# A change to a kernel

A Trainium2 kernel in Tile. Each change is traced through the code before it is run; then its result is given, and at the end why.

## The inputs

From the reference program:

~~~python
D_MODEL = 1024
BATCH = 1
SEQ = 128
DEPTH = 1
DEC_BATCH = 1
DEC_SEQ = 512
PAST_LEN = 128
GRID_W = 64
NA_HEADS = 8
HEAD_DIM = 64
NA_WIDTH = NA_HEADS * HEAD_DIM
WIN_R = 8
WIN_C = 16
ROPE_BASE = 10000.0
DN_HEADS = 8
DN_DK = 64
DN_DV = 64
DN_QK_WIDTH = DN_HEADS * DN_DK
DN_V_WIDTH = DN_HEADS * DN_DV
DN_CONV_CH = 2 * DN_QK_WIDTH + DN_V_WIDTH
CONV_W = 5
CHUNK = 64
D_FF = 4 * D_MODEL
N_MOD = 6
EPS = 1e-6
NEG_INF = -1e30
IN_SIZES = (NA_WIDTH, NA_WIDTH, NA_WIDTH, DN_CONV_CH, 2 * DN_HEADS, 2 * DN_HEADS, DN_V_WIDTH, D_MODEL, D_MODEL)
IN_COLS = 3 * NA_WIDTH + DN_CONV_CH + 4 * DN_HEADS + DN_V_WIDTH + 2 * D_MODEL
kernel_name = 'neighbourhood_deltanet_flow_step'
_drawn_inputs = setup_inputs
def setup_inputs(seed: int = 0) -> dict:
    key = jax.random.key(seed)
    ks = jax.random.split(key, 24)
    f32 = jnp.float32
    def nrm(k, shape, s):
        return jax.random.normal(k, shape, f32) * s
    dt = jnp.exp(jax.random.uniform(ks[16], (DEPTH, 2, DN_HEADS), f32, math.log(1e-3), math.log(1e-1)))
    return {
        'x_prompt': nrm(ks[0], (BATCH, SEQ, D_MODEL), 1.0),
        'x_sample': nrm(ks[1], (DEC_BATCH, DEC_SEQ, D_MODEL), 1.0),
        'c': nrm(ks[2], (DEC_BATCH, D_MODEL), 1.0),
        'cache_na_k': nrm(ks[3], (DEC_BATCH, DEPTH, NA_HEADS, PAST_LEN, HEAD_DIM), 1.0),
        'cache_na_v': nrm(ks[4], (DEC_BATCH, DEPTH, NA_HEADS, PAST_LEN, HEAD_DIM), 1.0),
        'state_delta': nrm(ks[5], (DEC_BATCH, DEPTH, 2, DN_HEADS, DN_DK, DN_DV), DN_DK ** -0.5),
        'c_ctx': nrm(ks[6], (D_MODEL,), 1.0),
        'w_ada': nrm(ks[7], (DEPTH, D_MODEL, N_MOD * D_MODEL), 0.5 * D_MODEL ** -0.5),
        'b_ada': nrm(ks[8], (DEPTH, N_MOD * D_MODEL), 0.02),
        'norm_pre1': 1.0 + nrm(ks[9], (DEPTH, D_MODEL), 0.05),
        'norm_post1': 1.0 + nrm(ks[10], (DEPTH, D_MODEL), 0.05),
        'norm_pre2': 1.0 + nrm(ks[11], (DEPTH, D_MODEL), 0.05),
        'norm_post2': 1.0 + nrm(ks[12], (DEPTH, D_MODEL), 0.05),
        'w_in': nrm(ks[13], (DEPTH, D_MODEL, IN_COLS), D_MODEL ** -0.5),
        'conv_w': nrm(ks[14], (DEPTH, CONV_W, DN_CONV_CH), CONV_W ** -0.5),
        'a_log': jnp.log(jax.random.uniform(ks[15], (DEPTH, 2, DN_HEADS), f32, 1.0, 16.0)),
        'dt_bias': dt + jnp.log(-jnp.expm1(-dt)),
        'dn_norm': 1.0 + nrm(ks[17], (DEPTH, DN_DV), 0.05),
        'na_rpb': nrm(ks[18], (DEPTH, NA_HEADS, 2 * WIN_R - 1, 2 * WIN_C - 1), 0.02),
        'w_ao': nrm(ks[19], (DEPTH, NA_WIDTH, D_MODEL), NA_WIDTH ** -0.5),
        'w_do': nrm(ks[20], (DEPTH, DN_V_WIDTH, D_MODEL), DN_V_WIDTH ** -0.5),
        'w_out': nrm(ks[21], (DEPTH, D_MODEL, D_MODEL), D_MODEL ** -0.5),
        'w_ff1': nrm(ks[22], (DEPTH, D_MODEL, D_FF), D_MODEL ** -0.5),
        'w_ff2': nrm(ks[23], (DEPTH, D_FF, D_MODEL), D_FF ** -0.5),
    }
def setup_inputs(seed=0):
    import zlib
    import numpy as np
    out = dict(_drawn_inputs(seed))
    spreads = {}
    factors = {'norm_post1': 3.523,
     'norm_pre2': 3.638,
     'norm_post2': 4.072,
     'dn_norm': 3.936,
     'na_rpb': 200.0,
     'cache_na_k': 2.699}
    for name, (base, spread) in spreads.items():
        noise = np.random.default_rng([zlib.crc32(name.encode()), seed]).standard_normal(out[name].shape)
        drawn = base * np.exp(spread * noise) if base else spread * noise
        out[name] = __import__('jax').numpy.asarray(drawn.astype(out[name].dtype))
    for name, factor in factors.items():
        out[name] = (out[name] * factor).astype(out[name].dtype)
    return out
~~~

## The kernel

This version passes the check below. Parts that the changes do not touch are left out, as marked.

~~~python
from contextlib import ExitStack
import numpy as np
import concourse.bass as bass
import concourse.tile as tile
from concourse import mybir
from concourse._compat import with_exitstack
F32 = mybir.dt.float32
F32R = mybir.dt.float32r
BF16 = mybir.dt.bfloat16
I32 = mybir.dt.int32
AF = mybir.ActivationFunctionType
ALU = mybir.AluOpType
AX = mybir.AxisListType
PSUM = bass.MemoryType.PSUM
P = 128
# ... lines 16 to 18 left out
HP = 4
EPS = 1e-6
NEG = -1e30
TILES = [(0, 128), (128, 128), (256, 128), (384, 128), (512, 128)]
HALVES = [(0, 320), (320, 320)]
FILL = ("qv", "vqmqmqmqmqmqmqmgmgagagagagagagaggagggggg")
PAIRS = [(0, 0), (1, 4), (2, 3), (3, 2), (4, 1)]
_CW = {}
def _const_arrays():
    p = np.arange(128)
    loc = p % 64
    same = (p[:, None] // 64) == (p[None, :] // 64)
    f64 = np.arange(64)
# ... lines 32 to 40 stand in the diff
            ("blk2", ((p[:, None] % 32) // 16) == np.arange(2)[None, :]),
            ("s16", (p[:, None] % 16) < np.arange(16)[None, :]),
            ("i16", (p[:, None] % 16) == np.arange(16)[None, :]),
            ("sel", (p[:, None] % 32) == np.arange(2)[None, :]),
        ],
        [
            ("m_gt", same & (p[:, None] > p[None, :])),
            ("m_ge", same & (p[:, None] >= p[None, :])),
            ("m_lt", same & (p[:, None] < p[None, :])),
            ("m_le", same & (p[:, None] <= p[None, :])),
# ... lines 51 to 56 stand in the diff
    for i, parts in enumerate(packs):
        off = 0
        out = []
        for n, a in parts:
            a = np.asarray(a, np.float32)
            _CW[n] = (i, off, a.shape[1])
            off += a.shape[1]
            out.append(a)
        res.append(np.ascontiguousarray(np.concatenate(out, 1)))
    return res
_CONST = _const_arrays()
def _rope_tables():
    nf = 16
    inv = np.float32(10000.0) ** (-np.arange(nf, dtype=np.float32) / np.float32(nf))
    pos = np.arange(512)
    cos = np.zeros((64, 512), np.float32)
    sin = np.zeros((64, 512), np.float32)
    for half, pp in ((0, pos // 64), (1, pos % 64)):
# ... lines 75 to 80 left out
    return np.concatenate([np.tile(cos, (2, 1)), np.tile(sin, (2, 1))], 1).astype(np.float32)
@with_exitstack
def body(ctx: ExitStack, tc: tile.TileContext, I, O, dbg=None):
    nc = tc.nc
    dbg = dbg or {}
    V, S, G, PE = nc.vector, nc.scalar, nc.gpsimd, nc.tensor
    def dump(name, ap):
        if name in dbg:
            nc.sync.dma_start(dbg[name], ap)
    cpool = ctx.enter_context(tc.tile_pool(name="cpool", bufs=1))
    wpool = ctx.enter_context(tc.tile_pool(name="wpool", bufs=4))
    pp = ctx.enter_context(tc.tile_pool(name="pp", bufs=2, space=PSUM))
    def ps_mm():
        return pp.tile([P, 512], F32, tag="mm", name="ps_mm", bufs=2)
    def ps_tp():
        return pp.tile([P, 512], F32, tag="tp", name="ps_tp", bufs=2)
    def ps_tb():
        return pp.tile([P, 512], F32, tag="tb", name="ps_tb", bufs=1)
    tcnt = [0]
    def ps_t3():
        tcnt[0] += 1
        return ps_tp() if tcnt[0] % 3 else ps_tb()
    def ps_st(i):
        return pp.tile([P, 512], F32, tag=f"st{i}", name=f"ps_st{i}", bufs=1)
    cst = [cpool.tile([P, _CONST[0].shape[1]], F32, tag="cst", name="cst"), None]
    nc.scalar.dma_start(cst[0], I["consts0"])
    def C(n):
        i, o, w = _CW[n]
        return cst[i][:, o : o + w]
# ... lines 110 to 114 left out
        V.tensor_scalar(i, x.bitcast(I32), 1, None, op0=ALU.logical_shift_right)
# ... lines 116 to 128 left out
        raw = pool[0].tile([P, 1024], F32, tag=tag, name="raw", bufs=pool[1])
# ... lines 130 to 132 left out
    def split(raw, kt, n, pool=None, eng=V):
        pool = pool or wpool
        hi = pool.tile([P, 1024], F32R, tag="whi", name="whi")
        lo = pool.tile([P, 1024], F32R, tag="wlo", name="wlo")
        S.copy(hi, raw)
        eng.tensor_tensor(lo, raw, hi.bitcast(F32), op=ALU.subtract)
# ... lines 139 to 160 left out
    with tc.tile_pool(name="small0", bufs=1) as sp0:
# ... lines 162 to 166 left out
        S.activation(th0, c2, AF.Tanh, scale=0.5)
        V.memset(csl, 0.0)
        V.scalar_tensor_tensor(th0, th0, 1.0, c2, op0=ALU.add, op1=ALU.mult)
        V.tensor_scalar(csl[:, :, 0:2], th0.rearrange("p (k r) -> p k r", r=2), 0.5, None, op0=ALU.mult)
    def ada_rows(c, pool):
        raws = [load_raw(I["w_ada"][c, :, i * 1024 : i * 1024 + 1024], tag=t).rearrange("p (k n) -> p k n", k=4)
                for i, t in enumerate(("whi", "wlo") if pool is gp else ("raw", "raw"))]
        ps = ps_mm()
# ... lines 175 to 179 left out
        S.copy(rows, ps[:, :256])
        return rows
    def ada_cols(rows, kk, dst, bcol, nsel, pool):
        pc = ps_mm()
        for i in range(2):
            PE.matmul(pc[:, 2 * i : 2 * i + 2], rows[:, i * 128 : i * 128 + 128], C("sel"), start=True, stop=True)
        V.tensor_scalar(dst[:, 0, kk], pc[:, 0:2], b_ada[:, bcol + kk : bcol + kk + 1], None, op0=ALU.add)
        t = pool.tile([P, 2], F32, tag="adat", name="adat", bufs=2)
        V.tensor_scalar(t, pc[:, 2:4], b_ada[:, bcol + 8 + kk : bcol + 9 + kk], 1.0, op0=ALU.add, op1=ALU.add)
        V.tensor_scalar(dst[:, 1, kk], t, npre[:, nsel * 8 + kk : nsel * 8 + kk + 1], None, op0=ALU.mult)
    def ada_gate(rows, which, j, pool):
        pc = ps_mm()
        PE.matmul(pc[:2, :256], C("sel"), rows, start=True, stop=True)
        gb, gn = [pool.tile([2, 256], F32, tag="gth", name="gbn", bufs=3) for i in range(2)]
        for i, x in enumerate((gb, gn)):
            nc.sync.dma_start(x, I["gate_c"][which, j, i])
        V.tensor_tensor(gb, gb, pc[:2, :256], op=ALU.add)
        V.tensor_tensor(gb, gb, gn, op=ALU.mult)
        nc.sync.dma_start(g_d[which, :, j * 256 : j * 256 + 256], gb)
    def gate_bcast(which, pool):
        gB = pool.tile([P, 2, D], F32, tag="gB", name="gB", bufs=1)
        for r in range(2):
            nc.scalar.dma_start(gB[:, r], g_d[which, r : r + 1, :].to_broadcast([P, D]))
        return gB
    hctx = ExitStack()
    hpool = hctx.enter_context(tc.tile_pool(name="hpool", bufs=1))
    hhi = hpool.tile([P, KT, T], F32R, tag="hhi", name="hhi")
    hlo = hpool.tile([P, KT, T], F32R, tag="hlo", name="hlo")
    gctx = ExitStack()
    gp = gctx.enter_context(tc.tile_pool(name="gp", bufs=3, side="right", reuse_waits="tile"))
    rctx = ExitStack()
    tk = rctx.enter_context(tc.tile_pool(name="tk", bufs=1))
    ba = tk.tile([P, 5, 32], F32, tag="ba", name="ba")
    kqS = tk.tile([P, 2, HP, 644], F32, tag="kqS", name="kqS")
# ... lines 214 to 233 stand in the diff
    with tc.tile_pool(name="xp", bufs=1, side="right") as xp:
        xh = [kqS.rearrange("p i a c -> p (i a c)")[:, i * 2560 : i * 2560 + 2560].rearrange("p (t c) -> p t c", t=5)
              for i in range(2)]
        xTs = [y.rearrange("p t c -> p (t c)").rearrange("p (k c) -> p k c", k=4) for y in (vt, kt)]
        xT = [y[:, k] for y in xTs for k in range(4)]
        rawp[:] = [xp, 6]
        with tc.manual_schedule(engines={mybir.EngineType.SP}):
            for t in range(5):
                for i in range(2):
                    nc.sync.dma_start(xh[i][:, t], I["x"][t, :, i * 512 : i * 512 + 512])
            ss = xp.tile([P, 5, 2], F32, tag="ss", name="ss")
            for a, b in ((0, 2), (2, 4), (4, 5)):
# ... lines 246 to 253 left out
                for t in range(a, b):
                    for i in range(2):
# ... lines 256 to 259 left out
                        (S.copy if i == 0 else V.tensor_copy)(xTs[i][:, :, t * 128 : t * 128 + 128], ps.rearrange("p (k c) -> p k c", k=4))
            zps = [ps_st(0), ps_st(1), ps_st(2), ps_tp(), ps_tp()]
            zw = [None] * 4
            AHEAD = 2
            for kk in range(KT + AHEAD):
                if kk in (1, 5):
                    for i in range(2):
                        zw[kk // 4 * 2 + i] = load_raw(I["w_z"][kk // 4 * 2 + i], pool=(cv, 4))
# ... lines 268 to 272 left out
                if k % 2 == 0:
                    zh, zl = split(zw[k // 2], 2, 512, eng=G)
                hf = xp.tile([P, T], F32, tag="sq", name="hf", bufs=3)
                for r, sl in ((0, slice(0, 128)), (1, slice(128, 640))):
                    S.activation(hhi[:, k, sl], xT[k][:, sl], AF.Identity,
                                 scale=mod1[:, 1, k, r : r + 1], bias=mod1[:, 0, k, r : r + 1])
                    V.tensor_scalar(hf[:, sl], xT[k][:, sl], mod1[:, 1, k, r : r + 1], mod1[:, 0, k, r : r + 1],
                                    op0=ALU.mult, op1=ALU.add)
                V.tensor_tensor(hlo[:, k], hf, hhi[:, k].bitcast(F32), op=ALU.subtract)
                for t in range(5):
                    a, w = TILES[t]
                    ah, al, bh, bl = hhi[:, k, a : a + w], hlo[:, k, a : a + w], zh[:, k % 2], zl[:, k % 2]
# ... lines 285 to 291 stand in the diff
    dump("hhi", hhi.bitcast(F32))
    dump("hlo", hlo.bitcast(F32))
    def tok_pairs(t, w):
        a, n = TILES[t]
        return [(hhi[:, k, a : a + n], hlo[:, k, a : a + n], *w[k]) for k in range(KT)]
    def feat_pairs(whi, wlo, half):
        a, w = HALVES[half]
        return [(whi[:, k], wlo[:, k], hhi[:, k, a : a + w], hlo[:, k, a : a + w]) for k in range(KT)]
    TS = [0] + [132 + 128 * t for t in range(4)]
    rawp[:] = [cv, 4]
    behind.append(lastd[0])
    for t in range(5):
        ps = zps[t]
        zz = cv.tile([P, 512], F32, tag="zz", name="zz", bufs=2)
        zt = cv.tile([P, 512], F32, tag="zt", name="zt", bufs=2)
        S.activation(zt, ps, AF.Tanh, scale=0.5)
        V.scalar_tensor_tensor(zz, zt, 1.0, ps, op0=ALU.add, op1=ALU.mult)
        G.tensor_tensor(zz, zz, dnw, op=ALU.mult)
        nc.scalar.dma_start(z_d[:, t], zz)
    wba = cv.tile([P, KT, 32], F32, tag="wba", name="wba")
    with tc.issue_after(lastd[0]):
        nc.sync.dma_start(wba, I["w_ba"])
    baT = cv.tile([P, T], F32, tag="baT", name="baT")
    for half in range(2):
        a, w = HALVES[half]
        ps = ps_mm()
        for k2 in range(2):
            for i, y in enumerate((hhi, hlo)):
# ... lines 320 to 323 left out
        S.copy(baT[:, a : a + w], ps[:, :w])
    ps = ps_mm()
    for t in range(5):
        a, w = TILES[t]
        PE.matmul(ps[:, 32 * t : 32 * t + 32], baT[:, a : a + w], C("sel32"), start=True, stop=True)
    S.copy(ba.rearrange("p t c -> p (t c)"), ps[:, :160])
    S.activation(ab[:, 32:48], ab[:, 0:16], AF.Exp)
    t1 = cv.tile([P, 5, 16], F32, tag="t1", name="t1")
    t2 = cv.tile([P, 5, 16], F32, tag="t2", name="t2")
    t3 = cv.tile([P, 5, 16], F32, tag="t3", name="t3")
    V.tensor_scalar(t1, ba[:, :, 0:16], -1.0, 80.0, op0=ALU.mult, op1=ALU.min)
    S.activation(t1, t1, AF.Exp)
    V.tensor_scalar(t1, t1, 1.0, None, op0=ALU.add)
    V.reciprocal(beta, t1)
    V.tensor_tensor(t1, ba[:, :, 16:32], ab[:, 16:32].unsqueeze(1).to_broadcast([P, 5, 16]), op=ALU.add)
    V.scalar_tensor_tensor(t2, t1, -1.0, t1, op0=ALU.mult, op1=ALU.max)
    S.activation(t2, t2, AF.Exp, scale=-1.0)
    V.tensor_scalar(t3, t2, 2.0, None, op0=ALU.add)
    V.reciprocal(t3, t3)
    V.tensor_tensor(t2, t2, t3, op=ALU.mult)
    V.tensor_tensor(t3, t2, t2, op=ALU.mult)
    po = cv.tile([P, 5, 16], F32, tag="po", name="po")
    V.tensor_scalar(po, t3, 2.0 / 17, 2.0 / 15, op0=ALU.mult, op1=ALU.add)
    for n in (13, 11, 9, 7, 5, 3, 1):
        V.tensor_tensor(po, po, t3, op=ALU.mult)
        V.tensor_scalar(po, po, 2.0 / n, None, op0=ALU.add)
    V.tensor_tensor(po, po, t2, op=ALU.mult)
# ... lines 351 to 365 stand in the diff
                  start=True, stop=True)
    S.activation(E4.rearrange("p a t h -> p (a t h)"), pe4[:, :160], AF.Exp)
    pg = ps_tp()
    for par in range(2):
        PE.matmul(pg[:, par * 80 : par * 80 + 80], C(f"h{par}"), gg.rearrange("p t h -> p (t h)"), start=True, stop=True)
    pgv = pg[:, :160].rearrange("p (r t d h) -> p r t d h", r=2, t=5, d=2)
    for hq in range(2):
        hs = slice(64 * hq, 64 * hq + 64)
        for par in range(2):
# ... lines 375 to 386 stand in the diff
        V.memset(b[:, 130:134], 0.0)
        V.memset(b[:, 646:648], 0.0)
    ss = cb.tile([P, 5, 8], F32, tag="ss", name="ss")
    vT = cb.tile([P, HP, 644], F32, tag="vT", name="vT")
    o, _ = _CW["h0"][1:]
    halves2 = cst[1][:, o + 127 : o + 129]
    for x in range(3):
        sT = (kqS[:, 1], kqS[:, 0], vT)[x]
        pss = ps_tb() if x == 0 else None
        for hp in range(HP):
            mt = 4 * x + hp
            whi, wlo = load_w(I["w_dn"][mt], KT, 128, eng=G)
# ... lines 399 to 402 left out
            S.copy(b[:, 2:130], ps0[:, 0:128])
            S.copy(b[:, 134:326], ps0[:, 128:320])
            S.copy(b[:, 326:646], ps1[:, :320])
            y = cb.tile([P, 644], F32, tag="y", name="y", bufs=2)
# ... lines 407 to 410 left out
            ty = cb.tile([P, 644], F32, tag="ty", name="ty", bufs=1)
            S.activation(ty, y, AF.Tanh, scale=0.5)
            V.scalar_tensor_tensor(sT[:, hp], ty, 1.0, y, op0=ALU.add, op1=ALU.mult)
            if x == 0:
                s2 = cb.tile([P, 644], F32, tag="s2", name="s2", bufs=2)
                S.activation(s2, sT[:, hp], AF.Square)
                for t in range(5):
                    PE.matmul(pss[:, 8 * t + 2 * hp : 8 * t + 2 * hp + 2], s2[:, TS[t] : TS[t] + 128], halves2, start=True, stop=True)
        for t in range(5) if x else ():
            ps = ps_t3()
# ... lines 421 to 427 stand in the diff
                S.activation(s2, ps, AF.Square)
                V.tensor_reduce(ss[:, t], s2.rearrange("p (h d) -> p h d", h=8), axis=AX.X, op=ALU.add)
        if x < 2:
            s4 = cb.tile([P, 40], F32, tag="s4", name="s4")
            V.tensor_scalar(s4, ss.rearrange("p t h -> p (t h)") if x else pss[:, :40], 4 * EPS, None, op0=ALU.add)
# ... lines 433 to 447 stand in the diff
            for par in range(2):
                sl = slice(64 * par, 64 * par + 64)
# ... lines 450 to 459 stand in the diff
    dctx = ExitStack()
    dpx = ExitStack()
    dp = dpx.enter_context(tc.tile_pool(name="dp", bufs=1, side="right", reuse_waits="tile"))
    dn = dctx.enter_context(tc.tile_pool(name="dn", bufs=1, reuse_waits="tile"))
# ... lines 464 to 480 stand in the diff
        return dp.tile([P, 512], F32, tag="tmp", name=name, bufs=2)
    def transpose4(src, out, ps=None):
        ps = ps_tp() if ps is None else ps
# ... lines 484 to 498 stand in the diff
    HS = [slice(0, 64), slice(64, 128)]
    def grams(m):
        res = [ps_tp().rearrange("p (i a d) -> p i a d", i=2, a=4) for hq in range(2)]
        for hp in range(HP):
            for par in range(2):
                a = TS[m] + 64 * par
                for hq, hs in enumerate(HS):
                    PE.matmul(res[hq][HS[par], :, hp], kqS[hs, 0, hp, a : a + 64], kqS[hs, :, hp, a : a + 64], start=True, stop=True)
        return res
    QD = [slice(32 * i, 32 * i + 32) for i in range(4)]
    seen = set()
    gr_d = tc.dram_tile([4, P, 1024], F32, name="gr_d")
    def prep(mf, mb, buf):
# ... lines 512 to 527 stand in the diff
                    nc.scalar.dma_start(gst.rearrange("p q i a d -> p (q i a d)"), gr_d[m - 1])
                    gr = [gst[:, hq] for hq in range(2)]
                else:
                    gr = grams(m)
                    if mf != mb:
                        for hq in range(2):
                            S.copy(gst[:, hq], gr[hq])
                        nc.scalar.dma_start(gr_d[m - 1], gst.rearrange("p q i a d -> p (q i a d)"))
            for hq in range(2):
                V.tensor_tensor(hq_view(U[:, d])[:, hq], gr[hq][:, 0], hq_view(DB)[:, hq], op=ALU.mult)
            kq = dn.tile([P, 512], F32, tag="KQD", name=f"KQD{d}", bufs=4)
            for hq in range(2):
                V.tensor_tensor(hq_view(kq)[:, hq], gr[hq][:, 1], hq_view(Dm)[:, hq], op=ALU.mult)
            KQD.append(kq)
            if d == 0:
                yield
        U5 = U.rearrange("p d (h b c) -> p b (d h) c", h=8, b=4)
        Ud = dp.tile([P, 16, 16], F32, tag="Ud", name="Ud")
        V.tensor_scalar(Ud, U5[:, 0], C("blk")[:, 0:1], None, op0=ALU.mult)
        for b in range(1, 4):
            V.scalar_tensor_tensor(Ud, U5[:, b], C("blk")[:, b : b + 1], Ud, op0=ALU.mult, op1=ALU.add)
        V.tensor_tensor(Ud, Ud, C("s16").unsqueeze(1).to_broadcast([P, 16, 16]), op=ALU.mult)
        Y = dp.tile([P, 16, 16], F32, tag="Yd", name="Yd")
        V.tensor_copy(Y, C("i16").unsqueeze(2).to_broadcast([P, 16, 16]))
        for q in range(15, 0, -1):
            w = 16 - q
            tq = dp.tile([P, 16, 16], F32, tag="tq", name="tq")
            V.stream_shuffle(tq[:, q:, :].rearrange("p c u -> p (c u)"), Y[:, q:, :].rearrange("p c u -> p (c u)"),
                             [q] * 16 + [16 + q] * 16)
            V.tensor_tensor(tq[:, q:, :], tq[:, q:, :], Ud[:, :, q].unsqueeze(1).to_broadcast([P, w, 16]), op=ALU.mult)
            V.tensor_tensor(Y[:, q:, :], Y[:, q:, :], tq[:, q:, :], op=ALU.subtract)
        Yp = dp.tile([P, 16, 32], F32, tag="Yp", name="Yp", bufs=2)
        Yx = Y.rearrange("p c u -> p u c")
        for b in range(2):
            V.tensor_scalar(Yp[:, :, 16 * b : 16 * b + 16], Yx, C("blk2")[:, b : b + 1], None, op0=ALU.mult)
        Zp = dp.tile([P, 16, 32], F32, tag="Zp", name="Zp")
        flat = lambda t: t.rearrange("p u c -> p (u c)")
        V.transpose(flat(Zp), flat(Yp))
        yield
        pg_ = ps_tb()
# ... lines 568 to 573 left out
        Gm = dp.tile([P, 16, 32], F32, tag="Gm", name="Gm")
        S.copy(flat(Gm), pg_)
        yield
        pc_ = ps_tb()
# ... lines 578 to 581 left out
        V.tensor_tensor(Yp[:, :, 16:32], Yp[:, :, 16:32], pc_.rearrange("p (u c) -> p u c", u=16)[:, :, 16:32], op=ALU.subtract)
        Zp = dp.tile([P, 16, 32], F32, tag="Zq", name="Zq")
        V.transpose(flat(Zp), flat(Yp))
        yield
        pg2 = ps_tb()
        for u in range(16):
            d, h = u // 8, u % 8
            for par in range(2):
                r1, r2 = QD[2 * par], QD[2 * par + 1]
                PE.matmul(pg2[r2, u * 32 : u * 32 + 32], U[r1, d, h * 64 + 32 : h * 64 + 64], Zp[r1, u], start=True, stop=True,
                          tile_position=(64 * par, 64 * par + 32))
        Gm = dp.tile([P, 16, 32], F32, tag="Gm", name="Gm")
        for par in range(2):
            r2 = QD[2 * par + 1]
            S.copy(flat(Gm)[r2], pg2[r2])
        yield
        pc2 = ps_tb()
        for h in range(8):
            for par in range(2):
                r1, r2 = QD[2 * par], QD[2 * par + 1]
                PE.matmul(pc2[r1, h * 32 : h * 32 + 32], Gm[r2, h], Yp[r2, h], start=True, stop=True,
                          tile_position=(64 * par + 32, 64 * par))
                PE.matmul(pc2[r2, h * 32 : h * 32 + 32], Yp[r2, 8 + h], Gm[r2, 8 + h], start=True, stop=True,
                          tile_position=(64 * par + 32, 64 * par + 32))
        YZ = [YZb[d][buf] for d in range(2)]
        for qd in range(4):
            c0 = 32 * (qd % 2)
            V.tensor_copy(h8(YZ[0])[QD[qd], :, c0 : c0 + 32], Yp[QD[qd], 0:8])
            S.copy(h8(YZ[1])[QD[qd], :, c0 : c0 + 32], Zp[QD[qd], 8:16])
        for par in range(2):
            r1, r2 = QD[2 * par], QD[2 * par + 1]
            S.activation(h8(YZ[0])[r1, :, 32:64], pc2[r1, :256].rearrange("p (h c) -> p h c", h=8), AF.Copy, scale=-1.0)
            S.activation(h8(YZ[1])[r2, :, 0:32], pc2[r2, :256].rearrange("p (h c) -> p h c", h=8), AF.Copy, scale=-1.0)
        prs.append(dict(YZ=YZ, KQD=KQD, m=(mf, mb)))
    def halves(si, m):
        a = si % 2
        return [(slice(64 * a, 64 * a + 64), m[0]), (slice(64 - 64 * a, 128 - 64 * a), m[1])]
# ... lines 619 to 632 stand in the diff
            ps = [ps_st(2 * hq).rearrange("p (i a d) -> p i a d", i=2, a=4) for hq in range(2)]
            for i in range(2):
                for hp in range(HP):
                    for d in range(2):
                        a = TS[m[d]] + ts[d].start
                        for hq, hs in enumerate(HS):
                            PE.matmul(ps[hq][ts[d], i, hp], kqS[hs, i, hp, a : a + 64], St[hs, d, hp], start=True, stop=True)
            kS = dn.tile([P, 512], F32, tag="kS", name="kS", bufs=1)
            for hq in range(2):
                V.tensor_tensor(hq_view(kS)[:, hq], ps[hq][:, 0], bhq(fx[2], hq), op=ALU.mult)
            V.tensor_tensor(r, r, kS, op=ALU.subtract)
            yield
        pv = ps_st(1)
        for h in range(8):
            hc = slice(h * 64, h * 64 + 64)
            for d in range(2):
                PE.matmul(pv[ts[d], hc], pr["YZ"][d][ts[d], hc], r[ts[d], hc], start=True, stop=True)
        if not last:
            vd = dn.tile([P, 512], F32, tag="vd", name="vd", bufs=1)
            V.tensor_tensor(h8(vd), h8(pv), bch(fx[1]), op=ALU.mult)
        vn = dn.tile([P, 512], F32, tag="vn", name="vn", bufs=1)
# ... lines 654 to 666 stand in the diff
                nc.scalar.dma_start(ot[sl], o_d[mm, sl])
            if St is not None:
                G.tensor_tensor(ot, ot, qS, op=ALU.add)
        yield
        if not last:
            pS = [ps_st(2 * d)[:, :256].rearrange("p (a d) -> p a d", a=4) for d in range(2)]
            for hp in range(HP):
                for hq, hs in enumerate(HS):
                    hc = slice(128 * hp + 64 * hq, 128 * hp + 64 * hq + 64)
                    for d in range(2):
                        PE.matmul(pS[d][hs, hp], kt[ts[d], m[d], hc], vd[ts[d], hc], start=True, stop=True)
            for d in range(2):
                if St is not None:
                    V.tensor_tensor(Sn[:, d], Sn[:, d], pS[d], op=ALU.add)
                else:
                    S.copy(Sn[:, d], pS[d])
            st[0] = Sn
        o1 = ps_st(1)
        for h in range(8):
            hc = slice(h * 64, h * 64 + 64)
            for d in range(2):
                PE.matmul(o1[ts[d], hc], pr["KQD"][d][ts[d], hc], vn[ts[d], hc], start=True, stop=True)
        if not first:
            V.tensor_tensor(ot, ot, o1, op=ALU.add)
        elif St is not None:
            V.tensor_tensor(ot, qS, o1, op=ALU.add)
        else:
            S.copy(ot, o1)
        if first:
# ... lines 696 to 702 stand in the diff
        s8 = dn.tile([P, 8], F32, tag="fs8", name="fs8", bufs=2)
        V.tensor_reduce(s8, h8(fz), axis=AX.X, op=ALU.add)
        V.tensor_tensor(s8, s8, rq2, op=ALU.mult)
        V.tensor_scalar(s8, s8, EPS, None, op0=ALU.add)
        rs = newton_rsqrt(dn, s8, 8, "fo")
        V.tensor_tensor(rs, rs, rq, op=ALU.mult)
        zt = dn.tile([P, 512], F32, tag="fzt", name="fzt")
        for sl, mm in hv:
            nc.scalar.dma_start(zt[sl], z_d[sl, mm])
        G.tensor_tensor(h8(zt), h8(zt), bch(rs), op=ALU.mult)
        V.tensor_tensor(ot, ot, zt, op=ALU.mult)
        yield
        yield
        yield
        oT = dn.tile([P, HP, 128], F32, tag="fzt", name="oT")
        transpose4(ot, oT)
        for sl, mm in hv:
            a = TILES[mm][0]
            nc.scalar.dma_start(od_d[:, :, a + sl.start : a + sl.stop].rearrange("a p t -> p a t"), oT[:, :, sl])
    def fill_v(c):
        w = load_tok(I["w_v"][c], 256)
        cs = slice(c * 256, c * 256 + 256)
        for t in range(5):
# ... lines 726 to 728 left out
            S.copy(vv[:, :256], ps[:, :256])
# ... lines 730 to 732 left out
            yield
    def fill_qk(i):
        hp, mi = i // 2, i % 2
        whi, wlo = load_w(I["w_qk"][i], KT, 128)
        for half in range(2):
# ... lines 738 to 740 left out
            S.activation(vv, ps[:, :320], AF.Copy, scale=(-0.125 if mi == 0 else 1.0))
            nc.sync.dma_start(qk_d[hp, mi, :, half * 320 : half * 320 + 320], vv)
            if mi == 1 and half == 0:
                nc.sync.dma_start(O["kc"][hp], vv[:, 0:128])
            yield
    def fill_gate(j):
        whi, wlo = load_w(I["w_gate"][j], KT, 128)
        for half in range(2):
# ... lines 749 to 751 left out
            S.activation(th, ps[:, :320], AF.Tanh, scale=0.5)
            nc.sync.dma_start(gt_d[j, :, half * 320 : half * 320 + 320], th)
            yield
    def fill_mod(i):
        rows = ada_rows(8 + i, gp)
        yield lambda: ada_cols(rows, i, mod2, 24, 1, gp)
    def fill_ada(i):
        rows = ada_rows(16 + i, gp)
        yield lambda: ada_gate(rows, i // 4, i % 4, gp)
    def dense(kinds):
# ... lines 762 to 764 left out
        for ch in kinds:
            i = cnt[ch]
            cnt[ch] += 1
            for new in fns[ch](i):
# ... lines 769 to 771 left out
                yield
# ... lines 773 to 775 left out
    prs, fin = [], []
    def ahead(offset, *gens):
        with tc.high_priority(offset=offset):
            for g in gens:
                next(g, None)
    for _ in dense(FILL[0]):
        pass
    with tc.manual_schedule(engines={mybir.EngineType.PE}):
        units = dense(FILL[1])
        fins = []
        def slot(*parts):
            for off, g in parts:
                ahead(off, g)
            fins.extend(fin)
            fin.clear()
            for f in fins:
                ahead(3000, f)
# ... lines 793 to 809 stand in the diff
                for i in range(0 if st[0] is not None else 1, 3):
                    slot((5000, s_))
# ... lines 812 to 819 stand in the diff
                    for hq, hs in enumerate(HS):
                        nc.scalar.dma_start(so[hq, :, d], st[0][hs, d])
                st[0] = dn.tile([P, 2, HP, 64], F32, tag="S", name="S0", bufs=2)
                for d in range(2):
                    for hq, hs in enumerate(HS):
                        nc.scalar.dma_start(st[0][hs, d], si_[hq, :, d])
            if n < 3:
# ... lines 827 to 833 stand in the diff
            slot()
    for _ in units:
        pass
    dump("od", od_d)
    behind.clear()
    dctx.close()
    rctx.close()
    lctx = ExitStack()
    mctx = ExitStack()
    mb = mctx.enter_context(tc.tile_pool(name="mb", bufs=1, reuse_waits="tile"))
    brh = [None, mb.tile([P, HP, T], F32R, tag="aoh", name="aoh")][::-1]
    brl = [None, mb.tile([P, HP, T], F32R, tag="aol", name="aol")][::-1]
    dop = mb.tile([P, KT, T], F32, tag="dop", name="dop")
    mg = mctx.enter_context(tc.tile_pool(name="mg", bufs=1, reuse_waits="tile"))
    mcx = ExitStack()
    mc = mcx.enter_context(tc.tile_pool(name="mc", bufs=1, reuse_waits="tile"))
    with (
        tc.tile_pool(name="at0", bufs=2, side="right", reuse_waits="tile") as at0,
        tc.tile_pool(name="at", bufs=2, side="right", reuse_waits="tile") as at,
    ):
        def load_vw(hp):
            vw = at.tile([P, 4, 2, 256], F32, tag="vw", name="vw", bufs=1)
            for b in range(4):
                for kt in range(2):
                    nc.scalar.dma_start(vw[:, b, kt], v_rc[4 * kt : 4 * kt + 4, W0[b] : W0[b] + 32, hp * 128 : hp * 128 + 256])
# ... lines 859 to 863 left out
        nc.scalar.dma_start(rope, I["rope"])
        ckT = at0.tile([P, HP, 128], F32, tag="ckT", name="ckT", bufs=1)
        nc.scalar.dma_start(ckT, I["ckT"])
        cvt = at0.tile([P, 512], F32, tag="cvt", name="cvt", bufs=1)
        nc.scalar.dma_start(cvt, I["cv"])
# ... lines 869 to 875 left out
        for hp in range(HP):
            if hp == 2:
# ... lines 878 to 965 left out
    if True:
        brh[1] = mc.tile([P, HP, T], F32R, tag="doh", name="doh")
        brl[1] = mc.tile([P, HP, T], F32R, tag="dol", name="dol")
        for hp in range(HP):
# ... lines 970 to 973 left out
        for i in (1, 0):
            if i == 0:
                mcx.close()
                gctx.close()
                fr = lctx.enter_context(tc.tile_pool(name="fr", bufs=5, side="right", reuse_waits="tile"))
                rawp[:] = [fr, 5]
                mp = lctx.enter_context(tc.tile_pool(name="mp", bufs=1, side="right", reuse_waits="tile"))
                mhi = mp.tile([P, 5, KT, 128], F32R, tag="mhi", name="mhi")
                mlo = mp.tile([P, 5, KT, 128], F32R, tag="mlo", name="mlo")
                woA = octx.enter_context(tc.tile_pool(name="woA", bufs=3, side="right", reuse_waits="tile"))
            for c in range(4):
# ... lines 985 to 987 left out
                for mi in range(2):
# ... lines 989 to 991 left out
                    for t0, t1 in TG:
                        sl = slice(t0 * 128, t1 * 128)
# ... lines 994 to 1007 left out
    h2p = lctx.enter_context(tc.tile_pool(name="h2p", bufs=1, reuse_waits="tile"))
    h2f = h2p.tile([P, 5, KT, 128], F32, tag="h2f", name="h2f")
    with (
        octx,
        tc.tile_pool(name="woB", bufs=5, side="right", reuse_waits="tile") as woB,
        tc.tile_pool(name="my", bufs=2, reuse_waits="tile") as my,
    ):
        gB1 = gate_bcast(0, my)
        load_wo(5, woB)
        for t in range(5):
# ... lines 1018 to 1033 left out
            for i in range(2):
                sl = slice(i * 512, i * 512 + 512)
# ... lines 1036 to 1056 left out
    fa = lctx.enter_context(tc.tile_pool(name="ffa", bufs=1, reuse_waits="tile"))
# ... lines 1058 to 1074 left out
    def ff1_first():
        c = f_tiles()
        w = {q: load_w(I["w_ff1"][0, i], 4, 256) for q, i in (((0, 0), 0), ((1, 0), 3), ((0, 1), 1), ((1, 1), 2))}
        for t0, t1 in TG:
            for fb in range(4):
# ... lines 1080 to 1085 left out
                rl = sm("rl")
# ... lines 1087 to 1098 left out
        def prod(raw, B, ps, first=True):
# ... lines 1100 to 1132 left out
        G.tensor_tensor(S2, A12, S2, op=ALU.add)
# ... lines 1134 to 1154 left out
        def op(name, x, neg=False):
# ... lines 1156 to 1188 left out
        def prod(name, w, ps, dst, first=True, new=False):
# ... lines 1190 to 1211 left out
        G.tensor_tensor(T2, B21, T2, op=ALU.add)
# ... lines 1213 to 1219 left out
    tpl = tctx.enter_context(tc.tile_pool(name="tpl", bufs=1, side="right", reuse_waits="tile"))
# ... lines 1221 to 1250 left out
    with tc.tile_pool(name="fin", bufs=2, side="right", reuse_waits="tile") as fin_:
        gB2 = gate_bcast(1, fin_)
        w = {(kh, nh): split(w2_raw(7, kh, nh), 2, 512) for nh in range(2) for kh in range(2)}
        for blk in (None, (0, 0), (1, 0), (0, 1), (1, 1)):
# ... lines 1255 to 1283 left out
            for i in range(2):
                sl = slice(i * 512, i * 512 + 512)
# ... lines 1286 to 1348 left out
def kernel(**inputs):
# ... lines 1350 to 1353 left out
    arrays, I, O = {}, {}, {}
    for n, v in a.items():
        arrays[f"in_{n}_dram"] = v
        I[n] = nc.dram_tensor(f"in_{n}_dram", v.shape, mybir.dt.from_np(v.dtype), kind="ExternalInput").ap()
    for n, s in _OUT.items():
        O[n] = nc.dram_tensor(f"out_{n}_dram", s, F32, kind="ExternalOutput").ap()
# ... lines 1360 to 1373 left out
~~~

## The check

Each version is built for the chip and then run in the instruction-level simulator with its race detector on. The run must end, and the outputs must be finite and agree with the reference within bounds. A version can fail by a data race, a semaphore race, a deadlock, NaN or inf, wrong values, a read of memory that it has not written, or a refusal by the build. The simulator fills memory that was never written with NaN and refuses most reads of bytes that still belong to an earlier tile. Tile gives a tile its slot at its first write; tiles of one tag take their slots in the order in which the code first writes them, while other ready work may be reordered; a deadlock over slots is found when the kernel is built.

## Change 1, to the kernel above

~~~diff
--- before.py
+++ after.py
@@ -32,9 +32,6 @@
     packs = [
         [
             ("ident", np.eye(128)),
-            ("mv_le", loc[:, None] <= f64[None, :]),
-            ("mv_lt", loc[:, None] < f64[None, :]),
-            ("mv_ge", loc[:, None] >= f64[None, :]),
             ("neg_up", NEG * (loc[:, None] > f64[None, :])),
             ("neg_lo", NEG * (loc[:, None] < f64[None, :])),
             ("blk", (loc[:, None] // 16) == np.arange(4)[None, :]),
@@ -51,6 +48,8 @@
             ("sel32", (p[:, None] % 32) == np.arange(32)[None, :]),
             ("h0", np.repeat(p[:, None] < 64, 128, 1)),
             ("h1", np.repeat(p[:, None] >= 64, 128, 1)),
+            ("rl", np.concatenate([(p[:, None] < 48) & (p[None, :] // 64 == p[:, None] % 16 // 8),
+                                   (p[:, None] >= 48) & (p[:, None] % 8 == np.arange(512)[None, :] // 64)], 1)),
         ],
     ]
     res = []
@@ -214,20 +213,21 @@
     kt = tk.tile([P, 5, 512], F32, tag="kt", name="kt")
     vt = tk.tile([P, 5, 512], F32, tag="vt", name="vt")
     beta = tk.tile([P, 5, 16], F32, tag="beta", name="beta")
-    ghi = tk.tile([P, 5, 16], F32R, tag="ghi", name="ghi")
-    glo = tk.tile([P, 5, 16], F32R, tag="glo", name="glo")
     E4 = tk.tile([P, 4, 5, 8], F32, tag="E4", name="E4")
     bp = tk.tile([P, 5, 16], F32, tag="bp", name="bp")
     EgS = tk.tile([P, 10, 2, 4], F32, tag="EgS", name="EgS")
-    SX = tk.tile([P, 10, 6, 8], F32, tag="SX", name="SX")
+    SX = tk.tile([P, 10, 5, 8], F32, tag="SX", name="SX")
     rq2 = tk.tile([P, 10, 8], F32, tag="rq2", name="rq2")
     z_d = tc.dram_tile([P, 5, 512], F32, name="z_d")
     qk_d = tc.dram_tile([HP, 2, P, T], F32, name="qk_d")
     v_d = tc.dram_tile([5, P, 512], F32, name="v_d")
+    vs_d = tc.dram_tile([2, 5, P, 512], F32, name="vs_d")
+    rl_d = tc.dram_tile([10, 72, 640], F32, name="rl_d")
     cvx = ExitStack()
     cv = cvx.enter_context(tc.tile_pool(name="cv", bufs=1, side="right", reuse_waits="tile"))
     rawp[:] = [cv, 4]
-    cst[1] = cv.tile([P, _CONST[1].shape[1]], F32, tag="cst1", name="cst1")
+    n1 = _CW["rl"][1]
+    cst[1] = cv.tile([P, n1], F32, tag="cst1", name="cst1")
     dnw = cv.tile([P, 512], F32, tag="dnw", name="dnw")
     ab = cv.tile([P, 64], F32, tag="ab", name="ab")
     cw = cv.tile([P, 60], F32, tag="cw", name="cw")
@@ -285,7 +285,7 @@
                     PE.matmul(zps[t], ah, bh, start=(k == 0), stop=False)
                     PE.matmul(zps[t], ah, bl, start=False, stop=False)
                     PE.matmul(zps[t], al, bh, start=False, stop=(k == KT - 1))
-            nc.sync.dma_start(cst[1], I["consts1"])
+            nc.sync.dma_start(cst[1], I["consts1"][:, :n1])
             nc.sync.dma_start(dnw, I["dn_norm_b"])
             nc.sync.dma_start(ab[:, 0:32], I["a_dt"])
             nc.sync.dma_start(cw, I["conv_c"])
@@ -351,15 +351,8 @@
     V.scalar_tensor_tensor(po, t1, 0.0, po, op0=ALU.max, op1=ALU.add)
     gg = cv.tile([P, 5, 16], F32, tag="gg", name="gg")
     V.scalar_tensor_tensor(gg, po, -1.0, ab[:, 32:48].unsqueeze(1).to_broadcast([P, 5, 16]), op0=ALU.mult, op1=ALU.mult)
-    S.copy(ghi, gg)
-    V.tensor_tensor(glo, gg, ghi.bitcast(F32), op=ALU.subtract)
     dump("gg", gg)
     dump("beta", beta)
-    mskr = tk.tile([P, 3, 128], F32R, tag="mskr", name="mskr")
-    MR = {}
-    for i, n in enumerate(("m_gt", "m_ge", "m_lt")):
-        S.copy(mskr[:, i], C(n))
-        MR[n] = mskr[:, i]
     pe4 = ps_tp()
     for i, (m, d) in enumerate((("m_le", 0), ("m_gt", 0), ("m_ge", 1), ("m_lt", 1))):
         PE.matmul(pe4[:, i * 40 : i * 40 + 40].rearrange("p (t h) -> p t h", t=5), C(m), gg[:, :, d * 8 : d * 8 + 8],
@@ -375,12 +368,37 @@
             S.activation(EgS[hs, par : par + 9 : 2, 0], pgv[hs, par, :, 0, hq::2], AF.Exp)
             S.activation(EgS[hs, 1 - par, 1], pgv[hs, par, 0, 1, hq::2], AF.Exp)
             S.activation(EgS[hs, 3 - par : 10 - par : 2, 1][:, ::-1], pgv[hs, par, 1:5, 1, hq::2], AF.Exp)
+    for md in range(10):
+        nc.sync.dma_start(rl_d[md], I["consts1"][0:72, n1 : n1 + 640])
+    with tc.tile_pool(name="ca", bufs=1, side="right", reuse_waits="tile") as ca:
+        for d, m in enumerate(("m_le", "m_ge")):
+            pa = [ps_tp(), ps_tp()]
+            for t in range(5):
+                PE.matmul(pa[t // 4][0:8, t % 4 * 128 : t % 4 * 128 + 128], gg[:, t, 8 * d : 8 * d + 8], C(m), start=True, stop=True)
+            a0 = ca.tile([8, 640], F32, tag="a0", name="a0")
+            S.copy(a0[:, 0:512], pa[0][0:8])
+            S.copy(a0[:, 512:640], pa[1][0:8, 0:128])
+            for i in range(3):
+                ap = ca.tile([8, 2, 640], F32R, tag="ap", name="ap", bufs=3)
+                S.copy(ap[:, 0], a0)
+                S.mul(ap[:, 1], a0, -1.0)
+                if i < 2:
+                    V.tensor_tensor(a0, a0, ap[:, 0].bitcast(F32), op=ALU.subtract)
+                av = ap.bitcast(F32).rearrange("h e (m t) -> h e m t", m=5)
+                dst = rl_d[5 * d : 5 * d + 5].rearrange("m r c -> m (r c)")
+                for par in range(2):
+                    o = (16 * i + 8 * par) * 640 + 128
+                    nc.sync.dma_start(dst[:, o : o + 8 * 704].rearrange("m (h x) -> h m x", x=704)[:, :, 0:64],
+                                      av[:, 0, :, 64 * par : 64 * par + 64])
+                o = (48 + 8 * i) * 640
+                nc.sync.dma_start(dst[:, o : o + 8 * 640].rearrange("m (h x) -> h m x", x=640)[:, :, 0:128], av[:, 1])
     cbx = ExitStack()
     cb = cbx.enter_context(tc.tile_pool(name="cb", bufs=1, side="right", reuse_waits="tile"))
-    SF, SB = [cb.tile([P, 5, 6, 8], F32, tag=n, name=n) for n in ("SF", "SB")]
+    SF, SB = [cb.tile([P, 5, 5, 8], F32, tag=n, name=n) for n in ("SF", "SB")]
     V.memset(SB[:, :, 0], 1.0)
     for x, i, j in ((SB, 1, 3), (SF, 2, 0), (SF, 3, 0), (SB, 3, 2)):
         G.tensor_copy(x[:, :, i], E4[:, j])
+    vsc = cb.tile([P, 2, 5, 8], F32, tag="vsc", name="vsc")
     cvb = [cb.tile([P, 648], F32, tag=f"cvb{i}", name=f"cvb{i}") for i in range(2)]
     for b in cvb:
         V.memset(b[:, 0:2], 0.0)
@@ -421,7 +439,11 @@
             for hp in range(HP):
                 PE.transpose(ps[:, hp * 128 : hp * 128 + 128], sT[:, hp, TS[t] : TS[t] + 128], ident)
             if x == 2:
-                S.activation(vt[:, t], ps, AF.Copy, scale=0.5)
+                for d in range(2):
+                    vs = cb.tile([P, 644], F32, tag="s2", name="vs", bufs=2)[:, :512]
+                    V.tensor_tensor(vs.rearrange("p (h d) -> p h d", h=8), ps.rearrange("p (h d) -> p h d", h=8),
+                                    vsc[:, d, t].unsqueeze(2).to_broadcast([P, 8, 64]), op=ALU.mult)
+                    nc.sync.dma_start(vs_d[d, t], vs)
             else:
                 S.copy(kt[:, t], ps)
                 s2 = cb.tile([P, 644], F32, tag="s2", name="s2", bufs=2)[:, :512]
@@ -433,15 +455,15 @@
             rs = newton_rsqrt(cb, s4, 40, "l2", post=(0.0625 if x == 0 else 1.0)).rearrange("p (t h) -> p t h", t=5)
             if x == 0:
                 for y in (SF, SB):
-                    G.tensor_copy(y[:, :, 5], rs)
+                    G.tensor_copy(y[:, :, 4], rs)
                 continue
             bb = bp.rearrange("p t (e h) -> p e t h", e=2)
             for d in range(2):
                 G.tensor_tensor(bb[:, d], beta[:, :, 8 * d : 8 * d + 8], rs, op=ALU.mult)
-            G.tensor_copy(SB[:, :, 4], bb[:, 1])
+            V.tensor_scalar(vsc[:, 1], bb[:, 1], 0.5, None, op0=ALU.mult)
+            V.scalar_tensor_tensor(vsc[:, 0], s4.rearrange("p (t h) -> p t h", t=5), 0.5, rs, op0=ALU.mult, op1=ALU.mult)
             for d in range(2):
                 G.tensor_tensor(bb[:, d], bb[:, d], rs, op=ALU.mult)
-            G.tensor_tensor(SF[:, :, 4], s4.rearrange("p (t h) -> p t h", t=5), rs, op=ALU.mult)
             G.tensor_copy(SF[:, :, 0], bb[:, 0])
             G.tensor_tensor(SF[:, :, 1], bb[:, 0], E4[:, 1], op=ALU.mult)
             G.tensor_tensor(SB[:, :, 2], bb[:, 1], E4[:, 2], op=ALU.mult)
@@ -450,10 +472,9 @@
                 G.tensor_copy(SX[sl, par : par + 9 : 2], SF[sl])
                 G.tensor_copy(SX[sl, 1 - par], SB[sl, 0])
                 G.tensor_copy(SX[sl, 3 - par : 10 - par : 2][:, ::-1], SB[sl, 1:5])
-            V.scalar_tensor_tensor(rq2, SX[:, :, 5], 4.0 / 64, SX[:, :, 5], op0=ALU.mult, op1=ALU.mult)
+            V.scalar_tensor_tensor(rq2, SX[:, :, 4], 4.0 / 64, SX[:, :, 4], op0=ALU.mult, op1=ALU.mult)
     cbx.close()
     cvx.close()
-    dump("vt", vt)
     od_d = tc.dram_tile([HP, P, T], F32, name="od_d")
     o_d = tc.dram_tile([5, P, 512], F32, name="o_d")
     gt_d = tc.dram_tile([16, P, T], F32, name="gt_d")
@@ -464,17 +485,16 @@
     rawp[:] = [gp, 2]
     idb = dn.tile([P, 128], BF16, tag="idb", name="idb")
     V.tensor_copy(idb, ident)
-    negb = dn.tile([P, 2, 64], BF16, tag="negb", name="negb")
+    negb = dn.tile([P, 3, 64], BF16, tag="negb", name="negb")
     V.tensor_copy(negb[:, 0], C("neg_up"))
     V.tensor_copy(negb[:, 1], C("neg_lo"))
+    V.tensor_scalar(negb[:, 2], C("neg_up"), -1.0, None, op0=ALU.mult)
     YZb = [[dn.tile([P, 512], F32, tag=f"YZ{d}{i}", name=f"YZ{d}{i}") for i in range(2)] for d in range(2)]
     for d in range(2):
         for i in range(2):
             V.memset(YZb[d][i], 0.0)
     def bch(ap):
         return ap.unsqueeze(2).to_broadcast([P, 8, 64])
-    def bcm(name):
-        return C(name).unsqueeze(1).to_broadcast([P, 8, 64])
     def h8(ap):
         return ap.rearrange("p (h d) -> p h d", h=8)
     def tmp(name):
@@ -484,15 +504,11 @@
         for hp in range(HP):
             PE.transpose(ps[:, hp * 128 : hp * 128 + 128], src[:, hp * 128 : hp * 128 + 128], ident)
         S.copy(out.rearrange("p a b -> p (a b)"), ps)
-    def decay(m, d, mv, stat, lower):
-        ps = ps_tb() if (m, d) == (0, 1) else ps_tp()
-        for i, g in enumerate((ghi, glo)):
-            W = dp.tile([P, 512], F32R, tag="W", name="W", bufs=2)
-            G.tensor_tensor(h8(W), bcm(mv), bch(g.bitcast(F32)[:, m, d * 8 : d * 8 + 8]), op=ALU.mult)
-            PE.matmul(ps, MR[stat], W, start=(i == 0), stop=False)
-        PE.matmul(h8(ps), idb, negb[:, lower].unsqueeze(1).to_broadcast([P, 8, 64]), start=False, stop=True)
+    def decay(rl, neg, ps, scale=1.0):
+        PE.matmul(ps, rl[:, 0:128], rl[:, 128:640], start=True, stop=False)
+        PE.matmul(h8(ps), idb, negb[:, neg].unsqueeze(1).to_broadcast([P, 8, 64]), start=False, stop=True)
         Dm = tmp("Dm")
-        S.activation(Dm, ps, AF.Exp)
+        S.activation(Dm, ps, AF.Exp, scale=scale)
         return Dm
     def hq_view(ap):
         return ap.rearrange("p (a q d) -> p q a d", a=4, q=2)
@@ -512,16 +528,22 @@
         U = dp.tile([P, 2, 512], F32, tag="U", name="U", bufs=2)
         KQD = []
         gr = None
+        rls = [dp.tile([72, 640], F32R, tag="RL", name="RL", bufs=2) for d in range(2)]
+        for d, m in ((0, mf), (1, mb)):
+            nc.scalar.dma_start(rls[d].bitcast(F32), rl_d[5 * d + m])
+        yield
         for d, m in ((0, mf), (1, mb)):
             known = m in seen
             if not known:
                 seen.add(m)
-            Dm = decay(m, d, "mv_le" if d == 0 else "mv_lt", "m_gt" if d == 0 else "m_ge", 0)
+            Dm = decay(rls[d], 2 * d, ps_tp() if m or d == 0 else ps_tb(), 1.0 - 2 * d)
             DB = tmp("DB")
-            G.tensor_tensor(h8(DB), h8(Dm), bch(bp[:, m, d * 8 : d * 8 + 8]), op=ALU.mult)
+            for h in range(8):
+                hc = slice(64 * h, 64 * h + 64)
+                S.activation(DB[:, hc], Dm[:, hc], AF.Copy, scale=bp[:, m, 8 * d + h : 8 * d + h + 1])
             if d == 1:
                 yield
-                Dm = decay(m, 1, "mv_ge", "m_lt", 1)
+                Dm = decay(rls[1], 1, ps_tp() if m else ps_tb())
             if gr is None or mf != mb:
                 gst = dp.tile([P, 2, 2, 4, 64], F32, tag="gst", name="gst")
                 if known:
@@ -619,14 +641,14 @@
     def rhs(si, m):
         r = dn.tile([P, 512], F32, tag="r", name="r", bufs=2)
         for d, (sl, mm) in enumerate(halves(si, m)):
-            G.tensor_tensor(h8(r)[sl], h8(vt[:, mm])[sl], bch(SX[:, si, 4])[sl], op=ALU.mult)
+            nc.scalar.dma_start(r[sl], vs_d[d, mm, sl])
         return r
     def step(si, pr, r, st, first, last=False):
         m = pr["m"]
         St = st[0]
         hv = halves(si, m)
         ts = [h[0] for h in hv]
-        fx = [SX[:, si, i] for i in range(6)]
+        fx = [SX[:, si, i] for i in range(5)]
         def bhq(f, hq):
             return f[:, hq::2].unsqueeze(2).to_broadcast([P, 4, 64])
         if St is not None:
@@ -654,13 +676,14 @@
         V.tensor_tensor(h8(vn), h8(pv), bch(fx[0]), op=ALU.mult)
         if St is not None:
             qS = dn.tile([P, 512], F32, tag="qS", name="qS", bufs=1)
-            for hq in range(2):
-                V.tensor_tensor(hq_view(qS)[:, hq], ps[hq][:, 1], bhq(fx[3], hq), op=ALU.mult)
+            for h in range(8):
+                S.activation(qS[:, 64 * h : 64 * h + 64], ps[h % 2][:, 1, h // 2], AF.Copy, scale=fx[3][:, h : h + 1])
         if not last:
             Sn = dn.tile([P, 2, HP, 64], F32, tag="S", name="S", bufs=2)
             if St is not None:
-                G.tensor_tensor(Sn.rearrange("p e a d -> p (e a) d"), St.rearrange("p e a d -> p (e a) d"),
-                                bch(EgS[:, si].rearrange("p e a -> p (e a)")), op=ALU.mult)
+                for d in range(2):
+                    for hp in range(HP):
+                        S.activation(Sn[:, d, hp], St[:, d, hp], AF.Copy, scale=EgS[:, si, d, hp : hp + 1])
         ot = dn.tile([P, 512], F32, tag="ot", name="ot", bufs=2)
         if not first:
             for sl, mm in hv:
@@ -696,7 +719,7 @@
             for sl, mm in hv:
                 nc.scalar.dma_start(o_d[mm, sl], ot[sl])
         else:
-            fin.append(finish_o(ot, hv, fx[5], rq2[:, si]))
+            fin.append(finish_o(ot, hv, fx[4], rq2[:, si]))
     def finish_o(ot, hv, rq, rq2):
         fz = dn.tile([P, 512], F32, tag="fz", name="fz")
         S.activation(fz, ot, AF.Square)
@@ -793,17 +816,18 @@
             ahead(4000, units)
         preps = [prep(*PAIRS[n], n % 2) for n in range(5)]
         for n in (0, 1):
+            ahead(3000, preps[n])
             for _ in range(3):
                 slot((3000, preps[n]))
         for _ in range(6):
             slot()
         for _ in range(4):
-            slot((3000, preps[0]))
-        slot()
+            slot((4500, preps[0]))
         st = [None]
         r = rhs(0, PAIRS[0])
         for n in range(5):
             P1, P2 = [preps[i] if i < 5 else iter(()) for i in (n + 1, n + 2)]
+            ahead(3000, P2)
             for a in range(2):
                 si = 2 * n + a
                 s_ = step(si, prs[n], r, st, (a == 0) if n == 0 else n <= 2, si == 9)
@@ -812,8 +836,6 @@
                     if i == 1 and si < 9:
                         with tc.high_priority(offset=4500):
                             r = rhs(si + 1, PAIRS[(si + 1) // 2])
-                    if n == 4 and i == 2:
-                        slot()
             if n == 0:
                 so, si_ = [x.rearrange("(e k) (a q v) -> q k e a v", e=2, q=2, v=64) for x in (O["st"], I["state"])]
                 for d in range(2):
@@ -827,7 +849,7 @@
                 slot((3000, P2))
             if n < 4:
                 for i in range(4):
-                    slot((3000, P1), *([(3000, P2)] if i < 2 else []))
+                    slot((4500, P1), *([(3000, P2)] if i < 2 else []))
             if n == 3:
                 dpx.close()
         for _ in range(3):
~~~

### Trace

1. The diff, in order.
 - Constants: `mv_le`, `mv_lt`, `mv_ge` leave pack 0; `rl` ([128, 640]) joins pack 1 as its last entry.
 - `tk`: `ghi`, `glo`, `mskr` go; `SX` has 5 rows, not 6. New DRAM tiles `vs_d` and `rl_d`. `cst[1]` is `n1` wide and its load is cut to `[:, :n1]`.
 - `ca` block: template DMAs, prefix-sum matmuls in two `tp` banks, three-way split, six DMAs per split group into `rl_d`.
 - `cb`: `SF`/`SB` with 5 rows, new `vsc`; `vs` (tag `s2`) goes to `vs_d` in place of `vt`.
 - `negb` gets a third plane; `decay` takes `rl`; tag `W` becomes `RL`; `prep` gets one more yield.
 - `DB`, `qS` and `Sn` move to ScalarE; `rhs` is two DMAs; `fx` is renumbered; slot calls change.

2. Do the constants still resolve? `n1 = _CW["rl"][1]` is the offset of the last entry, so all other pack-1 names lie below `n1`. `halves2` reads `o + 127 : o + 129`, across `h0` into `h1`, below `n1`. `neg_up`, `neg_lo`, `blk` stay in pack 0. The printed users of the `mv_` names, `MR`, `ghi` and `glo` are all removed. Closed.

3. Who writes which element of `rl_d`? The template gives rows 0..47 a left part `p//64 == r%16//8` and a zero right part; rows 48..71 get a zero left part and a right part `r%8 == col//64`. Piece i, half par starts at `(16 * i + 8 * par) * 640 + 128` and steps 704 = 640 + 64 per head. So row 16i+8par+h gets columns 128+64h to 128+64h+63. First: i=0, par=0, h=0 is row 0, column 128. Last: i=2, par=1 starts at 40*640+128 = 25728, and the view ends at 25728+5632 = 31360, inside 46080. The second DMA fills the left part of row 48+8i+h with `av[:, 1]`, the negated piece; at i=2 it ends at 72*640 = 46080 exactly. In bounds; the bytes not overwritten hold the template.

4. Is the template write ordered before the overlapping pieces? Both are sync DMAs, and the Trainium skill's DMA page says two DMAs through one engine are not ordered. Here `rl_d` is a `tc.dram_tile`, and Tile tracks write-after-write by the tile's accesses, so the later write waits on the earlier one's semaphore. The later reads `rl_d[5 * d + m]` from the scalar queue are tracked the same way. That closes B unless the tracker mishandles a stride-704 view, which the text does not show.

5. Does the new matmul give the old exponent? `pa` holds out[h, j] = sum over q of gg[q, h]*m[q, j]. For d=0, `m_le` gives an inclusive prefix sum a[j]. With `rl` the result at partition p, column 64h+j is a[64par+j] - a[p], the sum over p<q<=j. The old `m_gt` with `mv_le` gave q>p, q<=j: equal. For d=1, `m_ge` gives a suffix sum. The first use has scale 1-2 = -1, so a[p]-a[j] is the sum over p<=q<j, which is the old `m_ge` with `mv_lt`. Its mask is `negb[:, 2]` = +1e30 where loc>j, and the scale of -1 turns it into -1e30. The second use is a[j]-a[p], q from j to p-1, with `neg_lo`: the old `m_lt` with `mv_ge`. All three agree.

6. Does cancellation spoil accuracy? Three F32R pieces recover nearly the whole fp32 value, and both signs are rounded from the same `a0`. If |a| reaches several hundred, the exponent error is near 1e-4 at most, and large a comes with strong decay. A residual risk under F, not a failure.

7. The `ca` PSUM use. Per d, t=0..3 write 128 columns each of bank `pa[0]`, 4*128 = 512, and t=4 writes `pa[1][0:8, 0:128]`; the copies read exactly those parts. Every matmul has `start=True` and none accumulates, so a cleared bit loses nothing. `tp` has two slots, released by the copies. `a0` is overwritten by VectorE only after both ScalarE reads, a tracked dependency.

8. Is the V scaling the same? The old product was 0.5*ps*(s4*rs) for d=0 and 0.5*ps*(beta*rs) for d=1. `vsc[:, 0]` = 0.5*s4*rs. `vsc[:, 1]` reads `bb[:, 1]` before the second `G.tensor_tensor(bb[:, d], bb[:, d], rs...)`, hence beta*rs; Tile holds the later write behind that read. It is written at x=1 and read at x=2. In `rhs`, the `halves` slices cover partitions 0..63 and 64..127, so all of `r` is written. For si=9: a=1, d=0 takes 64..127 of tile 4, d=1 takes 0..63 of tile 1; the old SX row 9 held the same tile for that half. Equal.

9. Are rows 0..4 of `SF` and `SB` all written? SF: 0 and 1 from `bb[:, 0]`, 2 and 3 from `E4[:, 0]`, 4 from rs. SB: 0 by memset, 1 and 3 from E4, 2 from `bb[:, 1]`, 4 from rs at x=0. `rq2` and `finish_o` take row 4. No NaN fill is reached.

10. ScalarE operands. `DB` uses `bp[:, m, 8 * d + h : ...]`, a [P, 1] scale; the Trainium skill's ScalarE page allows per-partition scale operands. `qS` reads `ps[h % 2][:, 1, h // 2]`, matching head 2a+q, with column h of `fx[3]`. `Sn` covers all 2*4 blocks with `EgS[:, si, d, hp]`. ScalarE and VectorE both touch the `st0`/`st2` banks; Tile serializes same-bank pairs.

11. Is `RL` legal as F32R? The DMA writes `rls[d].bitcast(F32)` from an F32 DRAM tile, so no cast is requested on the scalar queue. The values were rounded by F32R outputs of `S.copy`/`S.mul`; the other entries are 0 and 1. Whether the builder demands that the producer of an F32R operand be typed F32R is not shown. This is the largest H risk. K=72 rows, M=128, N=512 is one bank.

12. Generator counts. `prep` now has 7 yields, so 8 calls. preps[0]: 1+3+4 = 8. preps[1]: 1+3, then 4 as P1. preps[2]: `ahead` 1, `slot((3000, P2))` 1, two in the P1 loop, then 4 = 8; preps[4] ends at n=3 before `dpx.close()`. `finish_o` has 3 yields, so 4 calls. With the n==4 slot removed, step si=9 appends `fin` in its last slot, where `fins` is stepped once, then three final slots: 4. Its last DMA is issued.

13. Slot deadlock over `RL`, bufs=2? P2's pair is first written at the start of iteration n; preps[n+1] has had four calls by then, its three decays among them already traced. preps[1] starts after preps[0]'s fourth call. `U`, `tmp` and `Ud` keep their old order, since the extra yield only moves the DMA ahead. PE's manual order needs nothing later to free these slots.

14. Space: `dp` +5120-4096 = +1024, `negb` +128; against that cst0 -768, `ghi`/`glo` -640, `SX` -320, `mskr` -1536. Net shrink. `ca` takes 2560+15360 bytes and closes before `cb` opens, with tile-level reuse waits.

15. Weighing: no printed line gives a certain fault. The riskiest accesses are the overlapping `rl_d` writes, closed by the tracked `tc.dram_tile`, and the bitcast load of `RL`, supported by pre-rounded data. The version is expected to build and to agree with the reference.

Verdict before the run: it passes the check (chance of passing: 76 in 100).

### Result

The version passed the check.

## Why change 1 passed

A near version deadlocked:

~~~text
DeadlockException: Deadlock detected!
Tile whi_2660 (needed by I-2662, InstTensorCopy from kernel.py::136) is waiting for a slot of tag 'whi' (without tag= or offset=, a tile's tag is its name) of pool 'wpool' (bufs=4); all of that tag's slots are held by raw_2643, whi_2167, whi_2173, whi_2582.
Tile raw_2998 (needed by I-2999, InstDMACopy from kernel.py::130) is waiting for a slot of tag 'raw' (without tag= or offset=, a tile's tag is its name) of pool 'gp' (bufs=2); all of that tag's slots are held by raw_2658, raw_2742.
[cut]
~~~

From that version to this one:

~~~diff
--- before.py
+++ after.py
@@ -537,5 +537,5 @@
             if not known:
                 seen.add(m)
-            Dm = decay(rls[d], 2 * d, ps_tb() if (m, d) == (0, 1) else ps_tp(), 1.0 - 2 * d)
+            Dm = decay(rls[d], 2 * d, ps_tp() if m or d == 0 else ps_tb(), 1.0 - 2 * d)
             DB = tmp("DB")
             for h in range(8):
@@ -544,5 +544,5 @@
             if d == 1:
                 yield
-                Dm = decay(rls[1], 1, ps_tp())
+                Dm = decay(rls[1], 1, ps_tp() if m else ps_tb())
             if gr is None or mf != mb:
                 gst = dp.tile([P, 2, 2, 4, 64], F32, tag="gst", name="gst")
~~~

The fragile place is pair `(0, 0)` in `prep`. There `gr` is set once, at d=0, by `grams(m)`, which takes two `ps_tp()` tiles, and tag `tp` has `bufs=2`. Because `mf != mb` is false, the d=1 pass reuses `gr`: `gr[hq][:, 0]` feeds `U[:, 1]`, and `gr[hq][:, 1]` is multiplied by the `Dm` of the second d=1 decay. Both `tp` slots therefore stay held until that `Dm` exists. A decay that asked for `tp` in between would wait for slots that only its own result can free.

The passing line is `Dm = decay(rls[1], 1, ps_tp() if m else ps_tb())`: with m=0 it takes `tb`. The first d=1 decay takes `tb` too. For the other pairs `gr` is fetched or computed again after the decays.

The near version wrote `decay(rls[1], 1, ps_tp())`. The other differing line picks the same bank in both versions. The printed message names only `whi` of `wpool` and `raw` of `gp`, with the rest cut. Those waits are likely downstream: PE is under `manual_schedule`, so later weight matmuls stand behind the stuck decay and their weight tiles are never released.

The rule is the code's slot count plus the build's slot check. The earlier kernel was protected inside `decay` by `ps_tb() if (m, d) == (0, 1) else ps_tp()`.

On a chip. No chip run of this version is shown, and a pass in the simulator leaves that open.

The trace in hindsight. The forecast was right, but no step examined the choice between `tp` and `tb` in `decay`, where the near version broke. Step 13 tested deadlock for `RL` and named `U`, `tmp` and `Ud`; its counts hold, and it left the two `tp` slots kept by `gr` untested. Step 7 recorded that `tp` has two slots, for the `ca` block only.

Step 1 is false in "six DMAs per split group": each pass over i issues three, two for par and one for the negated piece, so nine per d.

The sums of steps 3, 12 and 14 recount correctly. Step 11 rested on a guess about the F32R bitcast load; the build accepted it. Step 6's error size was an estimate; the outputs stayed within bounds. Step 4's doubt over the stride-704 views raised no race.

To carry over. When a change moves the choice of PSUM tag from a helper to its call sites, check each call against the tiles still held at that point, above all where one iteration reuses PSUM results of the previous one and they fill every slot of the tag.
